# A change to a kernel

A Trainium2 kernel in Tile for eight cores. Each change is traced through the code before it is run; then its result is given, and at the end why.

## The inputs

From the reference program:

~~~python
D_MODEL = 1024
BATCH = 1
SEQ = 512
DEPTH = 2
N_A_LAYERS = DEPTH // 2
N_B_LAYERS = DEPTH - N_A_LAYERS
S5_GROUP = 16
S5_GROUPS = D_MODEL // S5_GROUP
S5_STATE = 64
DT_MIN = 1e-3
DT_MAX = 1e-1
LAMBDA_RE_MAX = -1e-4
HEAD_DIM = 64
N_Q_HEADS = D_MODEL // HEAD_DIM
N_KV_HEADS = 4
Q_PER_KV = N_Q_HEADS // N_KV_HEADS
WINDOW = 128
BLOCK = 128
D_FF = 4 * D_MODEL
NORM_EPS = 1e-5
kernel_name = "yoco_s5_swa_sink_hybrid"
_drawn_inputs = setup_float32
def setup_float32(seed: int = 0) -> dict:
    key = jax.random.key(0)
    ks = jax.random.split(key, 26)
    f32 = jnp.float32
    nrm = lambda k, shape, s: jax.random.normal(k, shape, f32) * s
    G, P, GC, D = S5_GROUPS, S5_STATE, S5_GROUP, D_MODEL
    HQ = N_Q_HEADS * HEAD_DIM
    HKV = N_KV_HEADS * HEAD_DIM
    x = jax.random.normal(ks[0], (BATCH, SEQ, D), f32)
    norm_mix = 1.0 + nrm(ks[1], (DEPTH, D), 0.02)
    norm_mlp = 1.0 + nrm(ks[2], (DEPTH, D), 0.02)
    norm_kv = 1.0 + nrm(ks[3], (D,), 0.02)
    norm_final = 1.0 + nrm(ks[4], (D,), 0.02)
    s5_a_re = -0.5 + nrm(ks[5], (N_A_LAYERS, G, P), 0.01)
    s5_a_im = (jnp.pi * jnp.arange(P, dtype=f32))[None, None, :] + nrm(ks[6], (N_A_LAYERS, G, P), 0.01)
    s5_log_dt = jax.random.uniform(ks[7], (N_A_LAYERS, G), f32, math.log(DT_MIN), math.log(DT_MAX))
    s5_b_re = nrm(ks[8], (N_A_LAYERS, G, P, GC), (2.0 * GC) ** -0.5)
    s5_b_im = nrm(ks[9], (N_A_LAYERS, G, P, GC), (2.0 * GC) ** -0.5)
    s5_c_re = nrm(ks[10], (N_A_LAYERS, G, GC, P), P ** -0.5)
    s5_c_im = nrm(ks[11], (N_A_LAYERS, G, GC, P), P ** -0.5)
    s5_d = nrm(ks[12], (N_A_LAYERS, D), 1.0)
    s5_w_glu = nrm(ks[13], (N_A_LAYERS, D, 2 * D), D ** -0.5)
    s5_b_glu = nrm(ks[14], (N_A_LAYERS, 2 * D), 0.01)
    w_kv = nrm(ks[15], (D, 2 * HKV), D ** -0.5)
    b_kv = nrm(ks[16], (2 * HKV,), 0.01)
    w_q = nrm(ks[17], (N_B_LAYERS, D, HQ), D ** -0.5)
    b_q = nrm(ks[18], (N_B_LAYERS, HQ), 0.01)
    sinks = nrm(ks[19], (N_B_LAYERS, N_Q_HEADS), 0.5)
    w_o = nrm(ks[20], (N_B_LAYERS, HQ, D), HQ ** -0.5)
    b_o = nrm(ks[21], (N_B_LAYERS, D), 0.01)
    w_mlp_in = nrm(ks[22], (DEPTH, D, D_FF), D ** -0.5)
    w_mlp_out = nrm(ks[23], (DEPTH, D_FF, D), D_FF ** -0.5)
    return {"x": x, "norm_mix": norm_mix, "norm_mlp": norm_mlp, "norm_kv": norm_kv,
            "norm_final": norm_final, "s5_a_re": s5_a_re, "s5_a_im": s5_a_im,
            "s5_log_dt": s5_log_dt, "s5_b_re": s5_b_re, "s5_b_im": s5_b_im,
            "s5_c_re": s5_c_re, "s5_c_im": s5_c_im, "s5_d": s5_d, "s5_w_glu": s5_w_glu,
            "s5_b_glu": s5_b_glu, "w_kv": w_kv, "b_kv": b_kv, "w_q": w_q, "b_q": b_q,
            "sinks": sinks, "w_o": w_o, "b_o": b_o, "w_mlp_in": w_mlp_in,
            "w_mlp_out": w_mlp_out}
def setup_float32(seed=0):
    import zlib
    import numpy as np
    out = dict(_drawn_inputs(seed))
    spreads = {}
    factors = {'norm_mix': 6.371,
     'norm_kv': 8.0,
     'norm_final': 8.074,
     's5_a_re': 64.0,
     's5_b_glu': 8.0,
     'b_kv': 46.775,
     'b_q': 8.0,
     'sinks': 64.0,
     'b_o': 46.278}
    for name, (base, spread) in spreads.items():
        noise = np.random.default_rng([zlib.crc32(name.encode()), seed]).standard_normal(out[name].shape)
        drawn = base * np.exp(spread * noise) if base else spread * noise
        out[name] = __import__('jax').numpy.asarray(drawn.astype(out[name].dtype))
    for name, factor in factors.items():
        out[name] = (out[name] * factor).astype(out[name].dtype)
    return out
def setup_inputs():
    return {k: jnp.asarray(v).astype(jnp.bfloat16) for k, v in setup_float32(0).items()}
~~~

## The kernel

This version passes the check below.

~~~python
import numpy as np
import ml_dtypes
import concourse.bass as bass
from concourse import mybir
from concourse.kernels.custom_comms.operand import get_peer_info
from concourse.libnrt import PhysicalAddress, logical_to_physical_core_id
BF = mybir.dt.bfloat16
F32 = mybir.dt.float32
H16 = mybir.dt.float16
ALU = mybir.AluOpType
ACTF = mybir.ActivationFunctionType
AX = mybir.AxisListType
ALL = ("core_a", "core_b", "hbm")
G8 = [list(range(8))]
ENG3 = {mybir.EngineType.PE, mybir.EngineType.DVE, mybir.EngineType.Activation}
MAGIC = 12582912.0
EPS = 1e-5
TWO_PI = 6.2831853
def input_shard_spec():
    return {
        "s5_a_re": (None, ALL, None),
        "s5_a_im": (None, ALL, None),
        "s5_log_dt": (None, ALL),
        "s5_b_re": (None, ALL, None, None),
        "s5_b_im": (None, ALL, None, None),
        "s5_c_re": (None, ALL, None, None),
        "s5_c_im": (None, ALL, None, None),
        "s5_d": (None, ALL),
        "w_mlp_in": (None, None, ALL),
        "w_mlp_out": (None, ALL, None),
    }
def _consts():
    bf = ml_dtypes.bfloat16
    ident = np.eye(128, dtype=np.float32).astype(bf)
    fc = np.zeros((128, 78), np.float32)
    fc[:, 0:9] = np.arange(9)
    fc[:64, 9], fc[64:, 9] = .25, .5
    fc[:64, 10], fc[64:, 10] = .5, .75
    fc[:, 11] = .25
    fc[:64, 12], fc[64:, 12] = 1., -1.
    fc[:, 13] = TWO_PI * fc[:, 12]
    fc[:, 14:78] = np.arange(64)
    i = np.arange(64)[:, None]
    j = np.arange(192)[None, :]
    diff = i + 128 - j
    band = (diff >= 0) & (diff < 128)
    masks = np.zeros((8, 128, 192), np.float32)
    for r in range(8):
        ok = band & (64 * r - 128 + j >= 0)
        m = np.where(ok, 0.0, 1e30)
        masks[r] = np.concatenate([m, m], axis=0)
    return ident, fc, masks.reshape(1024, 192).astype(bf)
def kernel(tc, ins, outs):
    nc = tc.nc
    v_, s_, g_, t_, sy = nc.vector, nc.scalar, nc.gpsimd, nc.tensor, nc.sync
    out = outs[0]
    ident_np, fc_np, mask_np = _consts()
    ident_d = nc.inline_tensor(ident_np, name="c_ident")
    fc_d = nc.inline_tensor(fc_np, name="c_fc")
    mask_d = nc.inline_tensor(mask_np, name="c_mask")
    def bc(ap, axis, n):
        ap = ap.unsqueeze(axis)
        shp = list(ap.shape)
        shp[axis] = n
        return ap.to_broadcast(shp)
    def copyx(eng, o, i):
        if eng is s_:
            s_.copy(o, i)
        else:
            eng.tensor_copy(o, i)
    import contextlib
    with contextlib.ExitStack() as es:
        P = es.enter_context(tc.sbuf_pool(name="main", bufs=1))
        PS = es.enter_context(tc.psum_pool(name="ps", bufs=7))
        PZ = es.enter_context(tc.psum_pool(name="pz", bufs=1))
        def psum(shape, dt=F32, name="ps"):
            return PS.tile(shape, dt, tag="ps", name=name)
        def sb(shape, dt, name, tag=None):
            return P.tile(shape, dt, name=name, tag=tag or name)
        pid_s = sy.partition_id()
        pid_v = v_.partition_id()
        def place(arm):
            rank = arm.logical % 8
            phys = lambda r: logical_to_physical_core_id(arm.logical - rank + r, arm.node_id_4)
            return rank, lambda r: PhysicalAddress.from_phys(phys(r), node_id=arm.node_id_4)
        x = ins["x"]
        X1 = sb([128, 4, 1024], BF, "X1", "big")
        ar = sb([16, 128], BF, "ar")
        dr = sb([8, 128], BF, "dr")
        ldt = sb([128, 8], BF, "ldt")
        ident = sb([128, 128], BF, "ident")
        fc = sb([128, 78], F32, "fc")
        Y = sb([128, 2, 8, 16], BF, "Y")
        Cn = sb([128, 2, 2, 64], BF, "Cn")
        sy.dma_start(out=ident[:], in_=ident_d[:, :])
        for i, nm in enumerate(["s5_a_re", "s5_a_im"]):
            sy.dma_start(out=ar[8 * i:8 * i + 8, :].rearrange("g (a p) -> g a p", a=2), in_=bc(ins[nm][0], 1, 2))
        sy.dma_start(out=ldt[:], in_=ins["s5_log_dt"][0].partition_broadcast(128))
        sy.dma_start(out=fc[:], in_=fc_d[:, :])
        xv = x[0].rearrange("(k t u) d -> t k u d", t=2, u=4)
        for i, nm in enumerate(["s5_c_re", "s5_c_im"]):
            sy.dma_start(out=Cn[:, i, :, :], in_=bc(ins[nm][0].rearrange("g c p -> (g c) p"), 1, 2))
        for q in range(2):
            for t2 in range(2):
                sy.dma_start(out=X1[64 * t2:64 * t2 + 64, 2 * q:2 * q + 2, :], in_=xv[t2][:, 2 * q:2 * q + 2, :])
        for i, nm in enumerate(["s5_b_re", "s5_b_im"]):
            for d in range(2):
                g_.dma_start(out=Y[64 * d:64 * d + 64, i, :, :], in_=ins[nm][0].rearrange("g p c -> p g c"))
        sy.dma_start(out=dr[:].rearrange("g (t c) -> g t c", t=8), in_=bc(ins["s5_d"][0].rearrange("(g c) -> g c", c=16), 1, 8))
        gm = sb([128, 128], BF, "gm")
        sy.dma_start(out=gm[:], in_=ins["norm_mix"][0, bass.ds(pid_s * 128, 128)].partition_broadcast(128))
        wglu = sb([128, 8, 2048], BF, "wglu", "W")
        xr = sb([64, 1024], BF, "xr")
        NV = 48
        vec = sb([NV, 128], BF, "vec")
        brow = sb([1, 3600], BF, "brow")
        mask = sb([128, 192], BF, "mask")
        rows = lambda ap: ap.rearrange("(m p) -> m p", p=128)
        small = [
            (xr[:], x[0, bass.ds(pid_s * 64, 64), :]),
            (brow[:, 0:2048], ins["s5_b_glu"][:, :]),
            (vec[8:24, :], ins["norm_mlp"][:, :].rearrange("l (m p) -> (l m) p", p=128)),
            (vec[0:8, :], rows(ins["norm_mix"][1])),
            (vec[24:32, :], rows(ins["norm_kv"][:])),
            (vec[32:40, :], rows(ins["b_o"][0])),
            (vec[40:48, :], rows(ins["norm_final"][:])),
        ]
        late_small = [
            (brow[:, 2048:2560], ins["b_kv"][:].unsqueeze(0)),
            (brow[:, 2560:3584], ins["b_q"][:, :]),
            (brow[:, 3584:3600], ins["sinks"][:, :]),
            (mask[:], mask_d[bass.ds(pid_s * 128, 128), :]),
        ]
        for kc in range(8):
            sy.dma_start(out=wglu[:, kc, :], in_=ins["s5_w_glu"][0, kc * 128:kc * 128 + 128, :])
            if kc < 7:
                sy.dma_start(out=small[kc][0], in_=small[kc][1])
        win, wout = [], []
        win0 = sb([128, 8, 512], BF, "win0")
        def load_in(l, wi, trig=None, qs=(0, 1)):
            for q in qs:
                d = sy.dma_start(out=wi[:, 4 * q:4 * q + 4, :],
                                 in_=ins["w_mlp_in"][l, 512 * q:512 * q + 512, :].rearrange("(a p) f -> p a f", p=128))
                if trig is not None:
                    after(d, trig)
            if qs[0] == 0:
                win.append(wi)
        def load_out(l, wo, trig, qs=(0, 1)):
            for q in qs:
                d = sy.dma_start(out=wo[:, 2 * q:2 * q + 2, :],
                                 in_=ins["w_mlp_out"][l, 256 * q:256 * q + 256, :].rearrange("(a p) f -> p a f", p=128))
                after(d, trig)
            if qs[0] == 0:
                wout.append(wo)
        load_in(0, win0, None, (0,))
        wkv = sb([128, 8, 512], BF, "wkv")
        def behind(op, first):
            tc.add_manual_dep(op.ins, first.ins.name,
                              mybir.DependencyInfo(mybir.DependencyClass.NoSync, mybir.DependencyReason.SCHED_ONLY), reason="order")
            return op
        def load_kv(k0, k1, trig=None):
            d = sy.dma_start(out=wkv[:, k0:k1, :], in_=ins["w_kv"][128 * k0:128 * k1, :].rearrange("(a p) f -> p a f", p=128))
            if trig is not None:
                after(d, trig)
        wq = sb([128, 8, 1024], BF, "wq")
        W2 = sb([128, 16384], BF, "W2", "W")
        wo_ = W2[:, 0:8192].rearrange("p (a f) -> p a f", a=8)
        def after(dma, trig):
            tc.add_manual_dep(dma.ins, trig.ins.name,
                              mybir.DependencyInfo(mybir.DependencyClass.Sync, mybir.DependencyReason.DATA), reason="pace")
        wqr = W2[:, 8192:16384].rearrange("p (a f) -> p a f", a=8)
        def load_q(q, trig):
            after(sy.dma_start(out=wqr[:, 2 * q:2 * q + 2, :],
                               in_=ins["w_q"][0, 256 * q:256 * q + 256, :].rearrange("(a p) f -> p a f", p=128)), trig)
        def load_o(q, trig):
            if True:
                after(sy.dma_start(out=wo_[:, 4 * q:4 * q + 4, :],
                                   in_=ins["w_o"][0, 512 * q:512 * q + 512, :].rearrange("(a p) f -> p a f", p=128)), trig)
        tt = lambda o, a, b, op: v_.tensor_tensor(out=o, in0=a, in1=b, op=op)
        gt = lambda o, a, b, op: g_.tensor_tensor(out=o, in0=a, in1=b, op=op)
        tw = sb([128, 4], F32, "tw")
        preload = lambda i, src, fn: s_.activation(tw[:, i:i + 1], src, fn, scale=0.0)
        ones = sb([128, 128], BF, "ones")
        hones = sb([128, 128], H16, "hones")
        id2 = sb([128, 64], H16, "id2")
        pz = PZ.tile([128, 512], F32, name="pz")
        def warm(n):
            for _ in range(n):
                t_.matmul(pz[:].rearrange("p (a b) -> p a b", a=4), lhsT=ident[:], rhs=bc(ones[:], 1, 4), start=True, stop=True)
        nh = sb([128, 4], F32, "nh")
        qp = sb([128, 1], F32, "qp")
        epst = sb([128, 1], F32, "epst")
        Az = sb([128, 8, 144], H16, "Az")
        Az2 = sb([128, 8, 128], H16, "Az2")
        Bp = sb([128, 8, 240], H16, "Bp")
        zc = sb([128, 8, 65], H16, "zc")
        zs = sb([128, 8, 65], H16, "zs")
        id16 = sb([128, 128], H16, "id16")
        swp = sb([128, 128], H16, "swp")
        kva = sb([128, 10, 4, 64], H16, "kva")
        s5 = tc.manual_schedule(engines=ENG3 | {mybir.EngineType.Pool})
        s5.__enter__()
        v_.memset(ones[:], 1.0)
        v_.memset(hones[:], 0.0)
        for h in range(2):
            v_.memset(hones[64 * h:64 * h + 64, 64 * h:64 * h + 64], 1.0)
        v_.memset(nh[:], -0.5)
        v_.memset(qp[:], TWO_PI / 4)
        v_.memset(epst[:], EPS)
        v_.memset(Bp[:, :, 0:112], 0.0)
        v_.memset(Bp[:, :, 128:240], 0.0)
        v_.memset(zc[:, :, 0:1], 0.0)
        r8m = sb([128, 8, 64], F32, "r8m")
        v_.memset(r8m[:, :, 0:1], 0.0)
        v_.memset(zs[:, :, 0:1], 0.0)
        v_.tensor_copy(tw[:, 3:4], ones[:, bass.ds(pid_v, 1)])
        preload(0, ones[:, 0:1], ACTF.Exp)
        hT = sb([128, 8, 64], F32, "hT")
        jv, off, oc = fc[:, 0:9], fc[:, 9:11], fc[:, 11:12]
        sg, sg2, kk = fc[:, 12:13], fc[:, 13:14], fc[:, 14:78]
        dt = sb([128, 8], F32, "dt")
        s_.activation(dt[:], ldt[:], ACTF.Exp)
        pa = psum([128, 16], BF, "pa")
        t_.transpose(pa[:], ar[:], ident[0:16, 0:16])
        v_.tensor_copy(id16[:], ident[:])
        for h in range(2):
            v_.tensor_copy(id2[64 * h:64 * h + 64, :], id16[64 * h:64 * h + 64, 64 * h:64 * h + 64])
        v_.tensor_copy(swp[:, 0:64], id16[:, 64:128])
        v_.tensor_copy(swp[:, 64:128], id16[:, 0:64])
        lre = sb([128, 8], F32, "lre")
        aim = sb([128, 8], F32, "aim")
        dsk = sb([128, 8], F32, "dsk")
        red = sb([128, 8], F32, "red")
        f = sb([128, 8], F32, "f")
        f8 = sb([128, 2, 8], F32, "f8")
        mg = sb([128, 160], F32, "mg")
        an = sb([128, 160], F32, "an")
        rn = sb([128, 160], F32, "rn")
        lgj = lambda t: t[:, 0:144].rearrange("p (l g j) -> p l g j", l=2, g=8)
        jb = bc(bc(jv, 1, 2), 2, 8)
        v_.tensor_scalar(out=lre[:], in0=pa[:, 0:8], scalar1=-1e-4, scalar2=None, op0=ALU.min)
        v_.tensor_copy(aim[:], pa[:, 8:16])
        tt(red[:], lre[:], dt[:], ALU.mult)
        v_.scalar_tensor_tensor(out=f[:], in0=aim[:], scalar=0.15915494309189535, in1=dt[:], op0=ALU.mult, op1=ALU.mult)
        v_.tensor_scalar(out=f8[:, 0], in0=f[:], scalar1=8.0, scalar2=None, op0=ALU.mult)
        v_.tensor_scalar(out=f8[:, 1], in0=f8[:, 0], scalar1=MAGIC, scalar2=MAGIC, op0=ALU.add, op1=ALU.subtract)
        tt(f8[:, 0], f8[:, 0], f8[:, 1], ALU.subtract)
        a2 = sb([128, 8, 64], F32, "a2")
        rc = sb([128, 512], F32, "rc")
        rs_ = sb([128, 512], F32, "rs_")
        a2f = a2[:].rearrange("p g k -> p (g k)")
        gt(a2[:], bc(kk, 1, 8), bc(f8[:, 0], 2, 64), ALU.mult)
        tt(lgj(mg), jb, bc(bc(red[:], 1, 2), 3, 9), ALU.mult)
        v_.tensor_copy(mg[:, 144:160].rearrange("p (a g) -> p a g", a=2), bc(red[:], 1, 2))
        s_.activation(mg[:], mg[:], ACTF.Exp)
        preload(1, mg[:, 0:1], ACTF.Sin)
        g_.tensor_copy(r8m[:, :, 1:64], bc(lgj(mg)[:, 0, :, 8], 2, 63))
        ss = sb([128, 4], F32, "ss")
        junk = sb([128, 1024], BF, "junk", "part0")
        def square(u):
            s_.activation(junk[:], X1[:, u, :], ACTF.Square, accum_out=ss[:, u:u + 1])
        tt(lgj(an), jb, bc(bc(f[:], 1, 2), 3, 9), ALU.mult)
        tt(lgj(an), lgj(an), bc(bc(off, 2, 8), 3, 9), ALU.add)
        v_.tensor_scalar(out=an[:, 144:152], in0=f[:], scalar1=0.25, scalar2=None, op0=ALU.add)
        v_.tensor_copy(an[:, 152:160], f[:])
        v_.tensor_scalar(out=rn[:], in0=an[:], scalar1=MAGIC, scalar2=MAGIC, op0=ALU.add, op1=ALU.subtract)
        tt(an[:], an[:], rn[:], ALU.subtract)
        s_.activation(an[:], an[:], ACTF.Sin, scale=TWO_PI)
        ka = sb([128, 6, 8], F32, "ka")
        tt(ka[:, 0], lre[:], lre[:], ALU.mult)
        tt(ka[:, 1], aim[:], aim[:], ALU.mult)
        tt(ka[:, 0], ka[:, 0], ka[:, 1], ALU.add)
        v_.reciprocal(ka[:, 0], ka[:, 0])
        v_.tensor_scalar(out=rs_[:], in0=a2f, scalar1=MAGIC, scalar2=MAGIC, op0=ALU.add, op1=ALU.subtract)
        tt(rs_[:], a2f, rs_[:], ALU.subtract)
        pc = psum([128, 2, 128], BF, "pc")
        for i in range(2):
            t_.transpose(pc[:, i, :], Cn[:, i].rearrange("p a b -> p (a b)"), ident[:])
        pdk = psum([128, 8], BF, "pdk")
        t_.transpose(pdk[:], dr[:], ident[0:8, 0:8])
        CT = sb([128, 2, 8, 16], BF, "CT")
        for u in range(4):
            square(u)
            if u == 0:
                s_.copy(CT[:].rearrange("p a g c -> p a (g c)"), pc[:])
        s_.copy(dsk[:], pdk[:])
        s_.activation(rc[:], rs_[:], ACTF.Abs)
        s_.activation(rs_[:], rs_[:], ACTF.Sin, scale=sg2)
        s_.activation(rc[:], rc[:], ACTF.Sin, scale=-TWO_PI, bias=qp[:])
        L = sb([128, 160], F32, "L")
        tt(L[:], an[:], mg[:], ALU.mult)
        Lv = lgj(L)
        c1, s1 = L[:, 144:152], L[:, 152:160]
        Am = sb([128, 8, 9, 16], H16, "Am")
        At = sb([128, 8, 9, 16], H16, "At")
        stt = v_.scalar_tensor_tensor
        stt(out=ka[:, 1], in0=c1, scalar=-1.0, in1=lre[:], op0=ALU.add, op1=ALU.mult)
        tt(ka[:, 2], s1, aim[:], ALU.mult)
        stt(out=ka[:, 4], in0=c1, scalar=-1.0, in1=aim[:], op0=ALU.add, op1=ALU.mult)
        tt(ka[:, 3], s1, lre[:], ALU.mult)
        tt(ka[:, 1], ka[:, 1], ka[:, 2], ALU.add)
        tt(ka[:, 3], ka[:, 3], ka[:, 4], ALU.subtract)
        stt(out=ka[:, 4], in0=ka[:, 1], scalar=sg, in1=ka[:, 0], op0=ALU.mult, op1=ALU.mult)
        stt(out=ka[:, 5], in0=ka[:, 3], scalar=sg, in1=ka[:, 0], op0=ALU.mult, op1=ALU.mult)
        E = sb([128, 2, 8, 8], F32, "E")
        Et = sb([128, 2, 8, 8], F32, "Et")
        kb = lambda i: bc(bc(ka[:, i], 1, 2), 3, 8)
        Lr = Lv[:, :, :, 7::-1]
        tt(E[:], Lr, kb(4), ALU.mult)
        tt(Et[:], Lr, kb(5), ALU.mult)
        tt(E[:, 0], E[:, 0], Et[:, 1], ALU.add)
        tt(E[:, 1], E[:, 1], Et[:, 0], ALU.subtract)
        VT = sb([128, 8, 8, 16], H16, "VT")
        Vt = sb([128, 8, 8, 16], H16, "Vt", "part3")
        tt(Vt[:], bc(Y[:, 1], 2, 8), bc(E[:, 1], 3, 16), ALU.mult)
        tt(VT[:], bc(Y[:, 0], 2, 8), bc(E[:, 0], 3, 16), ALU.mult)
        tt(VT[:], VT[:], Vt[:], ALU.add)
        rsx = sb([128, 4], F32, "rsx")
        gt(At[:], bc(CT[:, 1], 2, 9), bc(Lv[:, 1], 3, 16), ALU.mult)
        g_.tensor_scalar(out=ss[:], in0=ss[:], scalar1=1.0 / 1024, scalar2=EPS, op0=ALU.mult, op1=ALU.add)
        gt(rsx[:], ss[:], nh[:], ALU.pow)
        gt(Am[:], bc(CT[:, 0], 2, 9), bc(Lv[:, 0], 3, 16), ALU.mult)
        for i in range(10):
            t_.matmul(pz[:].rearrange("p (a b) -> p a b", a=4), lhsT=CT[:, 0].rearrange("p g c -> p (g c)"), rhs=bc(ones[:], 1, 4), start=True, stop=True)
        pv_ = psum([128, 8, 128], H16, "pv")
        for g in range(8):
            t_.transpose(pv_[:, g, :], VT[:, g].rearrange("p t c -> p (t c)"), id16[:])
        V = sb([128, 8, 128], H16, "V")
        for h in range(2):
            s_.copy(V[:, 4 * h:4 * h + 4], pv_[:, 4 * h:4 * h + 4])
        rh = sb([128, 2, 512], H16, "rh")
        s_.copy(rh[:, 0], rc[:])
        s_.copy(rh[:, 1], rs_[:])
        preload(2, rc[:, 0:1], ACTF.Gelu_apprx_tanh)
        warm(4)
        un = sb([128, 8, 4, 16], H16, "un")
        for u in range(4):
            stt(out=un[:, :, u, :], in0=X1[:, u, bass.ds(pid_v * 128, 128)].rearrange("p (g c) -> p g c", c=16),
                scalar=rsx[:, u:u + 1], in1=gm[:].rearrange("p (g c) -> p g c", c=16), op0=ALU.mult, op1=ALU.mult)
        pu = psum([128, 8, 64], H16, "pu")
        for g in range(8):
            for t2 in range(2):
                h = slice(64 * t2, 64 * t2 + 64)
                t_.transpose(pu[h, g, :], un[h, g].rearrange("p u c -> p (u c)"), id16[h, h])
        U = sb([128, 8, 64], H16, "U")
        azv = Az[:].rearrange("p g (j c) -> p g j c", c=16)
        gt(azv[:, 0:4], Am[:, 0:4], At[:, 0:4], ALU.add)
        v_.tensor_copy(U[:], pu[:])
        tt(azv[:, 4:8], Am[:, 4:8], At[:, 4:8], ALU.add)
        Ud = sb([128, 8, 64], H16, "Ud")
        gt(Ud[:], U[:], bc(dsk[:], 2, 64), ALU.mult)
        p1 = psum([128, 8, 64], F32, "p1")
        p2 = psum([128, 8, 64], F32, "p2")
        for g in range(8):
            t_.matmul(p1[:, g, :], lhsT=V[:, g, :], rhs=U[:, g, :], start=True, stop=True)
        for g in range(8):
            t_.matmul(p2[0:64, g, :], lhsT=V[:, g, 64:128], rhs=U[:, g, :], start=True, stop=True)
            t_.matmul(p2[64:128, g, :], lhsT=V[:, g, 0:64], rhs=U[:, g, :], start=True, stop=True)
        v_.tensor_copy(Bp[:, :, 112:128], VT[:, :, 7, :])
        w1 = sb([128, 512], H16, "w1")
        w2 = sb([128, 512], H16, "w2")
        tt(w1[:], p1[:].rearrange("p g k -> p (g k)"), rc[:], ALU.mult)
        tt(w2[:], p2[:].rearrange("p g k -> p (g k)"), rs_[:], ALU.mult)
        tt(w1[:], w1[:], w2[:], ALU.add)
        z = sb([128, 512], H16, "z")
        v_.tensor_tensor_scan(out=z[:], data0=r8m[:].rearrange("p g k -> p (g k)"), data1=w1[:], initial=0.0,
                              op0=ALU.mult, op1=ALU.add)
        tt(zc[:, :, 1:65], z[:].rearrange("p (g k) -> p g k", g=8), rh[:, 0].rearrange("p (g k) -> p g k", g=8), ALU.mult)
        tt(zs[:, :, 1:65], z[:].rearrange("p (g k) -> p g k", g=8), rh[:, 1].rearrange("p (g k) -> p g k", g=8), ALU.mult)
        MT = sb([128, 8, 128], H16, "MT")
        for q in (1, 0):
            ps2 = psum([128, 4, 128], F32, "ps2")
            t_.matmul(ps2[:], lhsT=swp[:], rhs=Az[:, 4 * q:4 * q + 4, 16:144], start=True, stop=True)
            s_.copy(Az2[:, 4 * q:4 * q + 4, :], ps2[:])
            pm = psum([128, 4, 128], F32, "pm")
            for g4 in range(4):
                g = 4 * q + g4
                for tp in range(8):
                    t_.matmul(pm[:, g4, 16 * tp:128], lhsT=Bp[:, g, 112 - 16 * tp:240 - 16 * tp],
                              rhs=Az[:, g, 0:128 - 16 * tp], start=(tp == 0), stop=(tp == 7), skip_group_check=True)
            s_.copy(MT[:, 4 * q:4 * q + 4, :], pm[:])
        py = psum([128, 4, 128], F32, "py")
        terms = [(lambda g: Ud[:, g, :], lambda g: id16[:]), (lambda g: zc[:, g, 0:64], lambda g: Az[:, g, 16:144]),
                 (lambda g: zs[:, g, 0:64], lambda g: Az2[:, g]), (lambda g: U[:, g, :], lambda g: MT[:, g, :])]
        for i, (lt, rt_) in enumerate(terms):
            for g4 in range(4):
                for gh in range(2):
                    g = gh * 4 + g4
                    t_.matmul(py[64 * gh:64 * gh + 64, g4, :], lhsT=lt(g), rhs=rt_(g), start=(i == 0 and g4 == 0), stop=(i == 3),
                              skip_group_check=True)
        yg = sb([128, 8, 4, 16], H16, "yg")
        s_.activation(yg[:].rearrange("p t g c -> p g t c"), py[:].rearrange("p g (t c) -> p g t c", c=16), ACTF.Gelu_apprx_tanh)
        ysb = sb([128, 8, 64], H16, "ysb")
        yv = ysb[:].rearrange("p s (k t) -> p t (s k)", t=8)
        for b in range(2):
            pt = psum([128, 4, 64], H16, f"pt{b}")
            for t in range(4 * b, 4 * b + 4):
                for gh in range(2):
                    h = slice(64 * gh, 64 * gh + 64)
                    t_.transpose(pt[h, t - 4 * b, :], yg[h, t].rearrange("p g c -> p (g c)"), id16[h, h])
            copyx(s_ if b == 0 else v_, yv[:, 4 * b:4 * b + 4, :], pt[:])
        px = psum([128, 8, 64], BF, "px")
        for m in range(8):
            t_.transpose(px[:, m, :], xr[:, 128 * m:128 * m + 128], ident[0:64, 0:64])
        s_.copy(hT[:], px[:])
        pvec = psum([128, NV], BF, "pvec")
        t_.transpose(pvec[:], vec[0:NV, :], ident[0:NV, 0:NV])
        vc = sb([128, NV], F32, "vc")
        s_.copy(vc[:], pvec[:])
        gmix1, gmlp, gkv, bo, gfin = vc[:, 0:8], [vc[:, 8:16], vc[:, 16:24]], vc[:, 24:32], vc[:, 32:40], vc[:, 40:48]
        s5.__exit__(None, None, None)
        ya = sb([128, 8, 64], H16, "ya")
        with tc.collective(replica_groups=G8, shared_outs=[ya[:]], sems=1) as cc:
            n = cc.remote_dma_broadcast_einops(ya[:], ysb[:], remote_sem=cc.sems[0], rearrange="R p S f -> S p R f")
            trig = cc.last_trigger
            cc.wait_inc(cc.sems[0], n, acquire=[ya[:]])
        for _ in range(5):
            t_.matmul(pz[:], lhsT=id16[:], rhs=ysb[:].rearrange("p a b -> p (a b)"), start=True, stop=True)
        load_in(0, win0, trig, (1,))
        load_kv(2, 4, trig)
        sqs = sb([128, 8, 64], BF, "sqs")
        class Stats:
            def __init__(self):
                self.ps = psum([128, 64], F32, "pms")
            def piece(self, m0, m1):
                self.square(m0, m1)
                self.sum(m0, m1)
            def square(self, m0, m1):
                return s_.activation(sqs[:, m0:m1], hT[:, m0:m1], ACTF.Square)
            def sum(self, m0, m1):
                for m in range(m0, m1):
                    t_.matmul(self.ps[:], lhsT=ones[:], rhs=sqs[:, m, :], start=(m == 0), stop=(m == 7))
            def done(self):
                ms = P.tile([128, 64], F32, name="ms", tag="ms", bufs=2)
                v_.tensor_scalar(out=ms[:], in0=self.ps[:], scalar1=1.0 / 1024, scalar2=EPS, op0=ALU.mult, op1=ALU.add)
                return ms
        def mlp(l, produce, post, loads=None, late=None, more=lambda i: None, perm=lambda kc: None, mid=lambda trig: None, close=lambda: None):
            hg = P.tile([128, 4, 2, 64], H16, name=f"hg{l}", tag="hg")
            ag = [P.tile([128, 8, 2, 64], H16, name=f"ag{l}{q}", tag=f"ag{q}") for q in range(4)]
            with tc.collective(replica_groups=G8, shared_outs=[a[:] for a in ag], sems=4) as cc:
                for q in range(4):
                    produce(q)
                    tt(hg[:, q], hT[:, 2 * q:2 * q + 2, :], bc(gmlp[l][:, 2 * q:2 * q + 2], 2, 64), ALU.mult)
                    n = cc.remote_dma_broadcast_einops(ag[q][:], hg[:, q], remote_sem=cc.sems[q], repeat="R p k f -> S p R k f")
                    cc.wait_inc(cc.sems[q], n, acquire=[ag[q][:]])
                    if q == 2:
                        trig = cc.last_trigger
            if l == 1:
                for _ in range(6):
                    t_.matmul(pz[:, 0:256], lhsT=id16[:], rhs=hg[:, 0:2].rearrange("p a k f -> p (a k f)"), start=True, stop=True)
            close()
            if loads:
                loads(trig, cc.last_trigger)
            st = Stats()
            for q in range(4):
                last = st.square(2 * q, 2 * q + 2)
            if l == 0:
                after(s_.preload_act_table_set("natural_log_exp_and_others"), last)
            act = [P.tile([128, 512], BF, name=f"act{l}{m}", tag=f"act{m}") for m in range(4)]
            pu_ = [psum([128, 512], F32, f"up{l}{m}") for m in range(4)]
            for q in range(4):
                order = [(k, m) for k in range(2) for m in range(4)] if q < 3 else [(k, m) for m in range(4) for k in range(2)]
                for k, m in order:
                    t_.matmul(pu_[m][:].rearrange("p (r t) -> p r t", r=8), lhsT=win[l][:, 2 * q + k, 128 * m:128 * m + 128],
                              rhs=ag[q][:, :, k, :], start=(q == 0 and k == 0), stop=(q == 3 and k == 1))
            man = tc.manual_schedule(engines=ENG3)
            man.__enter__()
            rms = sb([128, 64], F32, f"rms{l}")
            for m in range(4):
                rl = P.tile([128, 512], H16, name="rl", tag="rl", bufs=2)
                s_.activation(rl[:], pu_[m][:], ACTF.Relu)
                tt(act[m][:], rl[:], rl[:], ALU.mult)
            st.sum(0, 8)
            blocks = ((0, 3), (3, 5), (5, 7), (7, 8))
            part = [P.tile([128, b1 - b0, 512], BF, name=f"part{l}{b0}", tag=f"part{b0}") for b0, b1 in blocks]
            red_ = [P.tile([128, 8, b1 - b0, 64], BF, name=f"red{l}{b0}", tag=f"red{b0}") for b0, b1 in blocks]
            with tc.collective(replica_groups=G8, shared_outs=[r[:] for r in red_], sems=4) as cc:
                def down(pd, n, m, c0, c1):
                    t_.matmul(pd[:], lhsT=wout[l][:, m, 128 * n:128 * n + 128], rhs=act[m][:, c0:c1], start=(m == 0), stop=(m == 3))
                first = [psum([128, 512], F32, "pd") for n in range(2)]
                for ms_ in ((0, 1), (2,), (3,)):
                    for n in range(2):
                        for m in ms_:
                            down(first[n], n, m, 0, 512)
                for n2, (b0, b1) in enumerate(blocks):
                    for n in range(b0, b1):
                        for c0, c1 in ((0, 512),) if n < 7 else ((0, 256), (256, 512)):
                            if n < 2:
                                pd = first[n]
                            else:
                                pd = psum([128, c1 - c0], F32, "pd")
                                for m in range(4):
                                    down(pd, n, m, c0, c1)
                            copyx(s_ if n % 2 and c1 != 256 else v_, part[n2][:, n - b0, c0:c1], pd[:])
                        perm(n)
                        if n == 0:
                            v_.reciprocal(rms[:], st.done()[:])
                    k = cc.remote_dma_broadcast_einops(red_[n2][:], part[n2][:], remote_sem=cc.sems[n2],
                                                       rearrange="R p n (S t) -> S p R n t")
                    cc.wait_inc(cc.sems[n2], k, acquire=[red_[n2][:]])
                    if n2 == 0:
                        mid(cc.last_trigger)
                trig = cc.last_trigger
            if late:
                late(trig)
            psm = {}
            def total(n2):
                b0, b1 = blocks[n2]
                psm[b0] = psum([128, b1 - b0, 64], F32, "psm")
                for r in range(8):
                    t_.matmul(psm[b0][:], lhsT=ident[:], rhs=red_[n2][:, r], start=(r == 0), stop=(r == 7))
            tms = {}
            def scale(m0, m1):
                tms[m0] = P.tile([128, m1 - m0, 64], F32, name=f"tm{m0}", tag=f"tm{m0}")
                tt(tms[m0][:], psm[m0][:], bc(rms[:], 1, m1 - m0), ALU.mult)
            def add(m0, m1, f=tt):
                f(hT[:, m0:m1, :], hT[:, m0:m1, :], tms[m0][:], ALU.add)
            pool = lambda *a: behind(gt(*a), trig)
            total(0)
            scale(0, 3)
            add(0, 3)
            total(1)
            scale(3, 5)
            add(3, 5, pool)
            post[0](0, 3)
            total(2)
            scale(5, 7)
            post[0](3, 5, pool)
            total(3)
            scale(7, 8)
            add(5, 7)
            add(7, 8)
            post[0](5, 7)
            post[0](7, 8)
            more(0)
            post[1](0, 3)
            post[1](3, 5)
            post[1](5, 7)
            post[1](7, 8)
            more(1)
            man.__exit__(None, None, None)
        th = sb([128, 8, 64], F32, "th")
        def glu(q):
            sl = slice(2 * q, 2 * q + 2)
            pgat = psum([128, 2, 64], F32, "pgat")
            pval = psum([128, 2, 64], F32, "pval")
            for pp, off in ((pgat, 1024), (pval, 0)):
                for i in range(2):
                    c = off + 128 * (2 * q + i)
                    t_.matmul(pp[:, i, :], lhsT=brow[0:1, c:c + 128], rhs=ones[0:1, 0:64], start=(i == 0), stop=False, skip_group_check=True)
                for i in range(2):
                    c = off + 128 * (2 * q + i)
                    for kc in range(8):
                        t_.matmul(pp[:, i, :], lhsT=wglu[:, kc, c:c + 128], rhs=ya[:, kc, :],
                                  start=False, stop=(kc == 7), skip_group_check=True)
            s_.activation(th[:, sl], pgat[:], ACTF.Tanh, scale=0.5)
            v_.scalar_tensor_tensor(out=th[:, sl], in0=th[:, sl], scalar=1.0, in1=pval[:], op0=ALU.add, op1=ALU.mult)
            v_.scalar_tensor_tensor(out=hT[:, sl], in0=th[:, sl], scalar=0.5, in1=hT[:, sl], op0=ALU.mult, op1=ALU.add)
        hk = sb([128, 8, 64], H16, "hk")
        hq = sb([128, 8, 64], H16, "hq")
        at = {}
        def kv_scale(m0, m1, f=tt):
            f(hk[:, m0:m1], hT[:, m0:m1], bc(gkv[:, m0:m1], 2, 64), ALU.mult)
            if m0 == 0:
                at["st"] = Stats()
                at["pk"] = psum([128, 4, 64], F32, "pk")
            at["st"].square(m0, m1)
        def kv_mm(m0, m1):
            pk = at["pk"]
            for kc in range(m0, m1):
                for m in range(4):
                    t_.matmul(pk[:, m, :], lhsT=wkv[:, kc, 128 * m:128 * m + 128], rhs=hk[:, kc, :],
                              start=(m == 0 and kc == 0), stop=False, skip_group_check=True)
            at["st"].sum(m0, m1)
        def q_hn(m0, m1, f=tt):
            sl = slice(m0, m1)
            f(hq[:, sl], hT[:, sl], bc(gmix1[:, sl], 2, 64), ALU.mult)
        def q_kc(kc):
            if kc == 0:
                at["pq"] = psum([128, 2, 4, 64], F32, "pq")
            for m in range(8):
                t_.matmul(at["pq"][:, m // 4, m % 4, :], lhsT=wq[:, kc, 128 * m:128 * m + 128], rhs=hq[:, kc, :],
                          start=(m == 0 and kc == 0), stop=False, skip_group_check=True)
        def q_more(i):
            if i == 0:
                q_hn(0, 4, gt)
                q_hn(4, 8)
            else:
                for kc in range(3):
                    q_kc(kc)
        bq = sb([1, 8, 128], BF, "bq")
        pair = lambda ap: ap.rearrange("p (a r m d) -> p a m r d", a=2, r=2, m=4)
        unpair = lambda ap: ap.rearrange("p (a m r d) -> p a m r d", a=2, r=2, m=4)
        m8 = sb([128, 8, 194], BF, "m8")
        def mid_loads(trig, last):
            load_out(0, sb([128, 4, 1024], BF, "wout0"), trig)
            for q in range(4):
                load_q(q, trig)
            for o, i in late_small:
                after(sy.dma_start(out=o, in_=i), trig)
            load_kv(0, 2, trig)
            load_kv(4, 6, trig)
            for kc in range(2):
                after(g_.tensor_copy(unpair(wq[:, kc, :]), pair(wqr[:, kc, :])), last)
        def late_work(trig):
            load_o(0, trig)
            psk = psum([128, 8], F32, "psk")
            for h in range(2):
                t_.matmul(psk[64 * h:64 * h + 64, :], lhsT=ones[0:1, 0:64],
                          rhs=brow[0:1, 3584:3600].rearrange("o (m r) -> r o m", r=2)[h], start=True, stop=True)
            g_.memset(kva[:, 0:2], 0.0)
            g_.tensor_copy(m8[:, :, 0:192], bc(mask[:], 1, 8))
            g_.memset(m8[:, :, 193:194], 1e30)
            s_.mul(m8[:, :, 192], psk[:], -1.0)
            s_.copy(unpair(bq[:].rearrange("p m d -> p (m d)")), pair(brow[:, 2560:3584]))
        def perm_q(n):
            if n < 6:
                copyx(v_ if n % 2 else s_, unpair(wq[:, n + 2, :]), pair(wqr[:, n + 2, :]))
        mlp(0, glu, (kv_scale, kv_mm), mid_loads, late_work, q_more, perm_q,
            lambda trig: load_kv(6, 8, trig))
        pk = at["pk"]
        man = tc.manual_schedule(engines=ENG3)
        man.__enter__()
        lms = sb([128, 64], F32, "lms")
        s_.activation(lms[:], at["st"].ps[:], ACTF.Ln, scale=1.0 / 1024, bias=epst[:])
        irs = sb([1, 64], H16, "irs")
        s_.activation(irs[:], lms[0:1, :], ACTF.Exp, scale=0.5)
        rs = sb([128, 64], F32, "rs")
        s_.activation(rs[:], lms[:], ACTF.Exp, scale=-0.5)
        for m in range(4):
            t_.matmul(pk[:, m, :], lhsT=brow[0:1, 2048 + 128 * m:2176 + 128 * m], rhs=irs[:], start=False, stop=True, skip_group_check=True)
        kvm = sb([128, 4, 64], H16, "kvm")
        tt(kvm[:], pk[:], bc(rs[:], 1, 4), ALU.mult)
        man.__exit__(None, None, None)
        shake = sb([1, 4], H16, "shake")
        with tc.collective(replica_groups=G8, shared_outs=[kva[:], shake[:]], sems=2) as cc:
            for arm in tc.SwitchCoreId([mybir.EngineType.Pool]):
                rank, pa = place(arm)
                for r in range(rank, min(rank + 3, 8)):
                    to = get_peer_info(arm.pa, pa(r))
                    cc.remote_dma(kva[:, 2 + rank], kvm[:], remote_sem=cc.sems[0], pid=to.peer_pid, routing_id=to.peer_routing_id,
                                  dma_engine_mask=to.peer_dma_mask)
                n = sum(get_peer_info(pa(r), arm.pa).peer_dma_mask.bit_count() for r in range(max(rank - 2, 0), rank + 1))
                cc.wait_inc(cc.sems[0], n, acquire=[kva[:]])
            passed = cc.remote_sem_update_broadcast(cc.sems[1]).ins
            cc.wait_inc(cc.sems[1], passed.remote_sem_inc(), acquire=[shake[:]])
        man = tc.manual_schedule(engines=ENG3)
        man.__enter__()
        qT = sb([128, 2, 4, 64], H16, "qT")
        for kc in range(3, 8):
            q_kc(kc)
        pq = at["pq"]
        for m in range(8):
            t_.matmul(pq[:, m // 4, m % 4, :], lhsT=bq[0:1, m, :], rhs=irs[:], start=False, stop=True, skip_group_check=True)
        kw = sb([128, 2, 3, 64], H16, "kw")
        vw = sb([128, 2, 3, 64], H16, "vw")
        psc, nm, pr, dn, dg = {}, {}, {}, {}, {}
        vw1 = sb([128, 2, 128], H16, "vw1")
        vw2 = sb([128, 2, 128], H16, "vw2")
        def scores(jj):
            for c, j in ((0, 2 * jj), (0, 2 * jj + 1), (1, 2 * jj), (1, 2 * jj + 1)):
                hh = slice(64 * (j % 2), 64 * (j % 2) + 64)
                t_.matmul(psc[j][:, c, 0:192], lhsT=qT[hh, j // 2, 2 * c:2 * c + 2, :].rearrange("p a t -> p (a t)"),
                          rhs=kw[hh, j // 2].rearrange("p s t -> p (s t)"), start=False, stop=True, skip_group_check=True)
        def smax(j):
            nm[j] = sb([128, 2], F32, f"nm{j}")
            v_.tensor_reduce(out=nm[j][:], in_=psc[j][:], axis=AX.X, op=ALU.min)
            pr[j] = sb([128, 2, 194], H16, f"pr{j}")
            dn[j] = sb([128, 2], F32, f"dn{j}")
            for c in range(2):
                s_.activation(pr[j][:, c, :], psc[j][:, c, :], ACTF.Exp, bias=nm[j][:, c:c + 1], scale=-1.0,
                              accum_out=dn[j][:, c:c + 1])
        def snorm(j):
            v_.reciprocal(dn[j][:], dn[j][:])
            dg[j] = sb([128, 2, 64], H16, f"dg{j}")
            gt(dg[j][:], bc(id2[:], 1, 2), bc(dn[j][:], 2, 64), ALU.mult)
        pps, pos, p1s, p2s = {}, {}, {}, {}
        def ptrans(j):
            pp = pps[j] = psum([128, 2, 2, 128], H16, f"pp{j}")
            for c in range(2):
                t_.transpose(pp[:, 0, c, :], pr[j][:, c, 0:128], id16[:])
                t_.transpose(pp[:, 1, c, :], pr[j][:, c, 64:192], id16[:])
        def pcopy(j, eng):
            pp = pps[j]
            p1s[j] = sb([128, 2, 128], H16, f"p1s{j}")
            p2s[j] = sb([128, 2, 128], H16, f"p2s{j}")
            v_.tensor_copy(p1s[j][:], pp[:, 0])
            copyx(eng, p2s[j][64:128], pp[64:128, 1])
        oT = sb([128, 8, 64], H16, "oT")
        def pv(j):
            pos[j] = psum([128, 2, 2, 64], F32, f"po{j}")
            po = pos[j][:, 0]
            t_.matmul(pos[j][:, 1], lhsT=hones[:], rhs=dg[j][:], start=True, stop=True)
            vt, vs = j // 2, slice(64 * (j % 2), 64 * (j % 2) + 64)
            for k in range(2):
                for h2 in range(2):
                    hh = slice(64 * h2, 64 * h2 + 64)
                    w, p = (vw1[:, vt, vs], p1s[j][:, :, hh]) if k == 0 else (vw2[64:128, vt, vs], p2s[j][64:128, :, hh])
                    t_.matmul(po[hh], lhsT=w, rhs=p, start=(k == 0), stop=(k == 1), skip_group_check=True)
        rb = [sb([128, 2, 64], F32, f"rb{j}") for j in range(4)]
        def rbc(j, eng):
            copyx(eng, rb[j][:], pos[j][:, 1])
        def mul(j):
            tt(oT[:, 2 * j:2 * j + 2, :], pos[j][:, 0], rb[j][:], ALU.mult)
        po2 = {}
        def oacc(ms_, qs=range(4)):
            for q in qs:
                if q not in po2:
                    po2[q] = psum([128, 2, 64], F32, f"po2{q}")
                for i in range(2):
                    n = 2 * q + i
                    for m in ms_:
                        t_.matmul(po2[q][:, i, :], lhsT=wo_[:, m, 128 * n:128 * n + 128], rhs=oT[:, m, :],
                                  start=(m == 0 and i == 0), stop=(m == 7), skip_group_check=True)
        for j in range(4):
            psc[j] = psum([128, 2, 194], F32, f"sc{j}")
            t_.matmul(psc[j][:].rearrange("p c k -> p (c k)"), lhsT=ident[:], rhs=m8[:, 2 * j:2 * j + 2, :].rearrange("p c k -> p (c k)"),
                      start=True, stop=False, skip_group_check=True)
        for jj in range(2):
            q_done = stt(out=qT[:, jj], in0=pq[:, jj], scalar=-0.125, in1=bc(rs[:], 1, 4), op0=ALU.mult, op1=ALU.mult)
        win_kv = kva[:, bass.ds(pid_v, 3)].rearrange("p s m t -> p m s t")
        v_.tensor_copy(kw[:], win_kv[:, 0:2])
        load_o(1, q_done)
        load_in(1, W2[:, 8192:12288].rearrange("p (a f) -> p a f", a=8), q_done)
        for jj in range(2):
            scores(jj)
        pvt = psum([128, 2, 2, 128], H16, "pvt")
        v_.tensor_copy(vw[:], win_kv[:, 2:4])
        for vt in range(2):
            for i in range(2):
                t_.transpose(pvt[:, vt, i, :], vw[:, vt, i:i + 2, :].rearrange("p s j -> p (s j)"), id16[:])
        warm(4)
        smax(0)
        smax(1)
        v_.tensor_copy(vw1[:], pvt[:, :, 0, :])
        v_.tensor_copy(vw2[64:128], pvt[64:128, :, 1, :])
        ptrans(0)
        warm(1)
        smax(2)
        snorm(0)
        pcopy(0, v_)
        ptrans(1)
        pv(0)
        smax(3)
        snorm(1)
        pcopy(1, v_)
        ptrans(2)
        pv(1)
        rbc(0, v_)
        snorm(2)
        mul(0)
        pcopy(2, s_)
        ptrans(3)
        pv(2)
        snorm(3)
        rbc(1, v_)
        pcopy(3, s_)
        mul(1)
        oacc((0, 1), (0,))
        pv(3)
        rbc(2, s_)
        mul(2)
        rbc(3, s_)
        oacc((2, 3, 4, 5), (0,))
        mul(3)
        hb = sb([128, 8, 64], F32, "hb", "th")
        g_.tensor_tensor(out=hb[:], in0=hT[:], in1=bc(bo, 2, 64), op=ALU.add)
        def oproj(q):
            oacc(range(8) if q else (6, 7), (q,))
            tt(hT[:, 2 * q:2 * q + 2], hb[:, 2 * q:2 * q + 2], po2[q][:], ALU.add)
        hf = sb([128, 8, 64], H16, "hf")
        fin = {}
        def fin_scale(m0, m1, f=tt):
            s_.activation(sqs[:, m0:m1], hT[:, m0:m1], ACTF.Square)
            f(hf[:, m0:m1], hT[:, m0:m1], bc(gfin[:, m0:m1], 2, 64), ALU.mult)
        def fin_mm(m0, m1):
            if m0 == 0:
                fin["pfs"] = [psum([128, 1], F32, f"pfs{h}") for h in range(2)]
                fin["pf"] = [psum([128, 4, 128], H16, f"pf{h}") for h in range(2)]
            for m in range(m0, m1):
                for h in range(2):
                    t_.matmul(fin["pfs"][h][64 * h:64 * h + 64, :], lhsT=sqs[:, m, :], rhs=ones[:, 0:1], start=(m == 0), stop=(m == 7))
                h = m // 4
                t_.transpose(fin["pf"][h][64 * h:64 * h + 64, m % 4, :], hf[:, m, :], id16[:])
        og = sb([128, 8, 512], BF, "og", "big")
        def last_loads(trig, last):
            load_out(1, W2[:, 12288:16384].rearrange("p (a f) -> p a f", a=4), trig)
            after(g_.memset(og[:], 0.0), last)
        mlp(1, oproj, (fin_scale, fin_mm), last_loads, close=lambda: man.__exit__(None, None, None))
        rf = sb([128, 1], F32, "rf")
        for h in range(2):
            hh = slice(64 * h, 64 * h + 64)
            s_.activation(rf[hh, :], fin["pfs"][h][hh, :], ACTF.Ln, scale=1.0 / 1024, bias=epst[hh, :])
        s_.activation(rf[:], rf[:], ACTF.Exp, scale=-0.5)
        of = sb([128, 512], BF, "of")
        for h in range(2):
            hh = slice(64 * h, 64 * h + 64)
            src = fin["pf"][h][hh].rearrange("p a b -> p (a b)")
            if h == 0:
                v_.tensor_scalar(out=of[hh], in0=src, scalar1=rf[hh], scalar2=None, op0=ALU.mult)
            else:
                s_.mul(of[hh], src, rf[hh])
        for h in range(2):
            sy.dma_start(out=out[0, 0:64, 512 * h:512 * h + 512], in_=of[64 * h:64 * h + 64, :])
        with tc.collective(replica_groups=G8, shared_outs=[og[:]], sems=4) as cc:
            for arm in tc.SwitchCoreId([mybir.EngineType.Pool]):
                rank, pa = place(arm)
                to = get_peer_info(arm.pa, pa(0))
                for i in range(4):
                    sl = slice(32 * i, 32 * i + 32)
                    cc.remote_dma(og[sl, rank], of[sl], remote_sem=cc.sems[i], pid=to.peer_pid, routing_id=to.peer_routing_id,
                                  dma_engine_mask=to.peer_dma_mask)
                if rank == 0:
                    n = sum(get_peer_info(pa(r), pa(0)).peer_dma_mask.bit_count() for r in range(8))
                    for i in range(4):
                        cc.wait_inc(cc.sems[i], n, acquire=[og[32 * i:32 * i + 32]])
        for i in range(4):
            h, t0 = i // 2, 32 * (i % 2)
            (s_ if i % 2 else sy).dma_start(out=out[0].rearrange("(s t) f -> t s f", t=64)[t0:t0 + 32, 1:8, 512 * h:512 * h + 512],
                                            in_=og[32 * i:32 * i + 32, 1:8])
~~~

## The check

Each version is built for the chip and then run in the instruction-level simulator with its race detector on. The run must end, and the outputs must be finite and agree with the reference within bounds. A version can fail by a data race, a semaphore race, a deadlock, NaN or inf, wrong values, a read of memory that it has not written, or a refusal by the build. The simulator fills memory that was never written with NaN and refuses most reads of bytes that still belong to an earlier tile. Tile gives a tile its slot at its first write; tiles of one tag take their slots in the order in which the code first writes them, while other ready work may be reordered; a deadlock over slots is found when the kernel is built.

## Change 1, to the kernel above

~~~diff
--- before.py
+++ after.py
@@ -100,15 +100,19 @@
         xv = x[0].rearrange("(k t u) d -> t k u d", t=2, u=4)
         for i, nm in enumerate(["s5_c_re", "s5_c_im"]):
             sy.dma_start(out=Cn[:, i, :, :], in_=bc(ins[nm][0].rearrange("g c p -> (g c) p"), 1, 2))
+        gm = sb([128, 128], BF, "gm")
+        gmt = sb([8, 128], BF, "gmt")
+        gsl = ins["norm_mix"][0, bass.ds(pid_s * 128, 128)]
         for q in range(2):
             for t2 in range(2):
                 sy.dma_start(out=X1[64 * t2:64 * t2 + 64, 2 * q:2 * q + 2, :], in_=xv[t2][:, 2 * q:2 * q + 2, :])
+            if q == 0:
+                sy.dma_start(out=gm[:], in_=gsl.partition_broadcast(128))
         for i, nm in enumerate(["s5_b_re", "s5_b_im"]):
             for d in range(2):
                 g_.dma_start(out=Y[64 * d:64 * d + 64, i, :, :], in_=ins[nm][0].rearrange("g p c -> p g c"))
         sy.dma_start(out=dr[:].rearrange("g (t c) -> g t c", t=8), in_=bc(ins["s5_d"][0].rearrange("(g c) -> g c", c=16), 1, 8))
-        gm = sb([128, 128], BF, "gm")
-        sy.dma_start(out=gm[:], in_=ins["norm_mix"][0, bass.ds(pid_s * 128, 128)].partition_broadcast(128))
+        sy.dma_start(out=gmt[:].rearrange("g (t c) -> g t c", t=8), in_=bc(gsl.rearrange("(g c) -> g c", c=16), 1, 8))
         wglu = sb([128, 8, 2048], BF, "wglu", "W")
         xr = sb([64, 1024], BF, "xr")
         NV = 48
@@ -220,6 +224,7 @@
         sg, sg2, kk = fc[:, 12:13], fc[:, 13:14], fc[:, 14:78]
         dt = sb([128, 8], F32, "dt")
         s_.activation(dt[:], ldt[:], ACTF.Exp)
+        Yg = sb([128, 2, 8, 16], H16, "Yg")
         pa = psum([128, 16], BF, "pa")
         t_.transpose(pa[:], ar[:], ident[0:16, 0:16])
         v_.tensor_copy(id16[:], ident[:])
@@ -276,14 +281,11 @@
         pc = psum([128, 2, 128], BF, "pc")
         for i in range(2):
             t_.transpose(pc[:, i, :], Cn[:, i].rearrange("p a b -> p (a b)"), ident[:])
-        pdk = psum([128, 8], BF, "pdk")
-        t_.transpose(pdk[:], dr[:], ident[0:8, 0:8])
         CT = sb([128, 2, 8, 16], BF, "CT")
         for u in range(4):
             square(u)
             if u == 0:
                 s_.copy(CT[:].rearrange("p a g c -> p a (g c)"), pc[:])
-        s_.copy(dsk[:], pdk[:])
         s_.activation(rc[:], rs_[:], ACTF.Abs)
         s_.activation(rs_[:], rs_[:], ACTF.Sin, scale=sg2)
         s_.activation(rc[:], rc[:], ACTF.Sin, scale=-TWO_PI, bias=qp[:])
@@ -310,33 +312,38 @@
         tt(Et[:], Lr, kb(5), ALU.mult)
         tt(E[:, 0], E[:, 0], Et[:, 1], ALU.add)
         tt(E[:, 1], E[:, 1], Et[:, 0], ALU.subtract)
+        drg = sb([8, 128], BF, "drg")
         VT = sb([128, 8, 8, 16], H16, "VT")
         Vt = sb([128, 8, 8, 16], H16, "Vt", "part3")
-        tt(Vt[:], bc(Y[:, 1], 2, 8), bc(E[:, 1], 3, 16), ALU.mult)
-        tt(VT[:], bc(Y[:, 0], 2, 8), bc(E[:, 0], 3, 16), ALU.mult)
+        tt(Vt[:], bc(Yg[:, 1], 2, 8), bc(E[:, 1], 3, 16), ALU.mult)
+        tt(VT[:], bc(Yg[:, 0], 2, 8), bc(E[:, 0], 3, 16), ALU.mult)
         tt(VT[:], VT[:], Vt[:], ALU.add)
         rsx = sb([128, 4], F32, "rsx")
+        gt(Yg[:], Y[:], bc(gm[:].rearrange("p (g c) -> p g c", c=16), 1, 2), ALU.mult)
         gt(At[:], bc(CT[:, 1], 2, 9), bc(Lv[:, 1], 3, 16), ALU.mult)
         g_.tensor_scalar(out=ss[:], in0=ss[:], scalar1=1.0 / 1024, scalar2=EPS, op0=ALU.mult, op1=ALU.add)
         gt(rsx[:], ss[:], nh[:], ALU.pow)
         gt(Am[:], bc(CT[:, 0], 2, 9), bc(Lv[:, 0], 3, 16), ALU.mult)
         for i in range(10):
             t_.matmul(pz[:].rearrange("p (a b) -> p a b", a=4), lhsT=CT[:, 0].rearrange("p g c -> p (g c)"), rhs=bc(ones[:], 1, 4), start=True, stop=True)
-        pv_ = psum([128, 8, 128], H16, "pv")
+        V = sb([128, 8, 128], H16, "V")
+        pv_ = [psum([128, 4, 128], H16, f"pv{h}") for h in range(2)]
         for g in range(8):
-            t_.transpose(pv_[:, g, :], VT[:, g].rearrange("p t c -> p (t c)"), id16[:])
-        V = sb([128, 8, 128], H16, "V")
+            t_.transpose(pv_[g // 4][:, g % 4, :], VT[:, g].rearrange("p t c -> p (t c)"), id16[:])
         for h in range(2):
-            s_.copy(V[:, 4 * h:4 * h + 4], pv_[:, 4 * h:4 * h + 4])
+            s_.copy(V[:, 4 * h:4 * h + 4], pv_[h][:])
+        pdk = psum([128, 8], F32, "pdk")
+        t_.matmul(pdk[:], lhsT=drg[:], rhs=ident[0:8, 0:8], start=True, stop=True)
         rh = sb([128, 2, 512], H16, "rh")
         s_.copy(rh[:, 0], rc[:])
         s_.copy(rh[:, 1], rs_[:])
         preload(2, rc[:, 0:1], ACTF.Gelu_apprx_tanh)
-        warm(4)
+        warm(1)
+        gt(drg[:], dr[:], gmt[:], ALU.mult)
         un = sb([128, 8, 4, 16], H16, "un")
         for u in range(4):
-            stt(out=un[:, :, u, :], in0=X1[:, u, bass.ds(pid_v * 128, 128)].rearrange("p (g c) -> p g c", c=16),
-                scalar=rsx[:, u:u + 1], in1=gm[:].rearrange("p (g c) -> p g c", c=16), op0=ALU.mult, op1=ALU.mult)
+            v_.tensor_scalar(out=un[:, :, u, :], in0=X1[:, u, bass.ds(pid_v * 128, 128)].rearrange("p (g c) -> p g c", c=16),
+                             scalar1=rsx[:, u:u + 1], scalar2=None, op0=ALU.mult)
         pu = psum([128, 8, 64], H16, "pu")
         for g in range(8):
             for t2 in range(2):
@@ -348,6 +355,7 @@
         v_.tensor_copy(U[:], pu[:])
         tt(azv[:, 4:8], Am[:, 4:8], At[:, 4:8], ALU.add)
         Ud = sb([128, 8, 64], H16, "Ud")
+        s_.copy(dsk[:], pdk[:])
         gt(Ud[:], U[:], bc(dsk[:], 2, 64), ALU.mult)
         p1 = psum([128, 8, 64], F32, "p1")
         p2 = psum([128, 8, 64], F32, "p2")
~~~

### Trace

1. The hunks, in order.
   - Loads: `gm` moves up between the two `X1` halves. New `gmt` [8,128] BF is loaded from `gsl` in the same layout as `dr`.
   - New tile `Yg` [128,2,8,16] H16 is declared after the `dt` Exp.
   - The early `pdk` transpose and the early `dsk` copy are removed.
   - New tile `drg` [8,128] BF. The `Vt` and `VT` products now read `Yg` in place of `Y`. A Pool product `gt(Yg[:], Y[:], ...)` is added.
   - `pv_` splits into two PSUM tiles of tag "ps". `pdk` becomes an F32 matmul of `drg` with `ident`. `warm(4)` becomes `warm(1)`. `gt(drg[:], dr[:], gmt[:], ALU.mult)` is added. `un` drops the `gm` factor and becomes a `tensor_scalar`.
   - `s_.copy(dsk[:], pdk[:])` moves to just before `Ud`.

2. The loads. `gsl` is 128 elements at `pid_s * 128`. `gm` gets them on all 128 partitions. `gmt` uses `bc(gsl.rearrange("(g c) -> g c", c=16), 1, 8)`, which is [8,8,16], against `gmt[:].rearrange("g (t c) -> g t c", t=8)`, also [8,8,16]. The shapes match. Both are issued from `sy`, so the register `pid_s` belongs to the issuing engine. Both are plain BF to BF, with no cast. Space grows by about 256 + 512 + 256 bytes per partition for `gmt`, `Yg` and `drg`; this is small.

3. The algebra. Formerly `un` = x · rsx · gm, where channel (g, c) carries gm. U has c on its partitions, and V is built from B with c on the same axis, so scaling B by gm at [g, c] equals scaling U for that path. `bc(gm[:].rearrange("p (g c) -> p g c", c=16), 1, 2)` is [128,2,8,16], equal to `Y[:]`. The skip term becomes dsk · gm, which `drg` = dr · gmt supplies in the (t, c) layout. `Bp` takes `VT[:, :, 7, :]`, which is scaled too, so the MT term is consistent. The intended values agree.

4. Who writes `Yg` before its first read? The code order is:
   - `Yg = sb([128, 2, 8, 16], H16, "Yg")`, only a declaration;
   - `tt(Vt[:], bc(Yg[:, 1], 2, 8), bc(E[:, 1], 3, 16), ALU.mult)`, a DVE read;
   - `tt(VT[:], bc(Yg[:, 0], 2, 8), bc(E[:, 0], 3, 16), ALU.mult)`, a DVE read;
   - `tt(VT[:], VT[:], Vt[:], ALU.add)`;
   - `rsx = sb(...)`;
   - `gt(Yg[:], Y[:], ...)`, the first and only write.

   The write stands after both reads.

5. Could the different engines save it, with Pool reaching the product early while DVE is still on `E`? Dependencies come from the order in which the instructions are traced. A read traced with no earlier write gets no read-after-write edge. The later write gets a write-after-read edge on the reads, so Pool's product must wait until `Vt` and `VT` have read `Yg`. The region between `s5.__enter__()` and `s5.__exit__` is a manual schedule over PE, DVE, Activation and Pool, so neither engine's own stream exchanges these lines to repair the order. Nothing makes DVE wait for Pool here; the edge runs the other way.

6. Is there another writer of those bytes under that name? The printed text has none: the `Y` DMAs write `Y`, and tag "Yg" is used once, with `bufs=1`. So 512 bytes per partition of a tile with no first write are read. A tile gets its slot at its first write, so at the read the tile has no contents of its own. In memory it is NaN fill or another tile's bytes. This holds on every core and every schedule.

7. The same question for `drg`. `t_.matmul(pdk[:], lhsT=drg[:], rhs=ident[0:8, 0:8], start=True, stop=True)` stands after the V copies. `gt(drg[:], dr[:], gmt[:], ALU.mult)` stands after `warm(1)`, later. Again the only writer follows the reader. PE would take unwritten bytes and pass them through `pdk`, `dsk` and `Ud` into `py`. This is a second instance of the same fault, later in the chain.

8. PSUM slots. Tag "ps" has 7 buffers. The first writes run pa, pc, pv0, pv1, pdk, pu, p1, then p2 as the eighth, which takes pa's slot. pa's readers are the early `lre` and `aim` lines, long finished. ps2 then takes pc's slot, released by the CT copy, and pm takes pv0's, released by the first V copy. `pdk` is released by `s_.copy(dsk[:], pdk[:])`, which precedes the `Az2` copies on ACT. No slot cycle appears.

9. Banks and operands. Each `pv_` half is 4·128·2 = 1024 bytes, within a bank, and the fp16 transpose writes unit-step runs of even length starting on 4-byte boundaries, the form the Trainium skill gives as landing right in PSUM. `pdk` F32 [128,8] is 32 bytes; K = 8 on both operands, M = 128, N = 8, so the shapes are legal. The Pool products have only SBUF operands, which keeps Pool away from PSUM.

10. The moved `dsk` copy: ACT writes `dsk` after the `pdk` matmul in code, and Pool reads it in `gt(Ud[:], ...)` on the next line, so that pair is ordered. `rsx` is written by Pool before the `un` lines. ACT waits only for PE here, and PE's `pu` transposes wait for DVE's `un`; no circle forms.

11. Weighing. The read of `Yg` by the `Vt` product comes first and is certain; the read of `drg` by PE follows. If the simulator let the read through, NaN would spread into VT, but the read itself is the earlier event. A builder refusing a tile with no slot is the lesser alternative. The forecast is that the version fails with a read of memory never written.

Verdict before the run: it reads memory that it has not written, or goes out of bounds (chance of passing: 3 in 100).

### Result

The version read memory that it had not written, or went out of bounds.

~~~text
concourse.bass_interp.WorkerFailure: Worker process crashed during simulation: 1 (exit code 1), 2 (exit code 1), 3 (exit code 1), 4 (exit code 1), 5 (exit code 1), 6 (exit code 1), 7 (exit code 1), 8 (exit code 1)
Worker 1 raised RuntimeError: Attempt to read data for sbuf tensor Yg_196 (id: 43) accessed memory that's uninitialized
(The other workers' errors are in this exception's `raised`, and on stderr.)
~~~

## Trying a fix

Step 4 found this fault: `Yg_196` in the message is the tile `Yg`, read by the `Vt` product before its only writer is traced. Step 7 names the same slip in `drg`. Each Pool product must precede its first reader, so both lines move up.

~~~diff
--- before.py
+++ after.py
@@ -316,9 +316,9 @@
         VT = sb([128, 8, 8, 16], H16, "VT")
         Vt = sb([128, 8, 8, 16], H16, "Vt", "part3")
+        gt(Yg[:], Y[:], bc(gm[:].rearrange("p (g c) -> p g c", c=16), 1, 2), ALU.mult)
         tt(Vt[:], bc(Yg[:, 1], 2, 8), bc(E[:, 1], 3, 16), ALU.mult)
         tt(VT[:], bc(Yg[:, 0], 2, 8), bc(E[:, 0], 3, 16), ALU.mult)
         tt(VT[:], VT[:], Vt[:], ALU.add)
         rsx = sb([128, 4], F32, "rsx")
-        gt(Yg[:], Y[:], bc(gm[:].rearrange("p (g c) -> p g c", c=16), 1, 2), ALU.mult)
         gt(At[:], bc(CT[:, 1], 2, 9), bc(Lv[:, 1], 3, 16), ALU.mult)
         g_.tensor_scalar(out=ss[:], in0=ss[:], scalar1=1.0 / 1024, scalar2=EPS, op0=ALU.mult, op1=ALU.add)
@@ -333,4 +333,5 @@
         for h in range(2):
             s_.copy(V[:, 4 * h:4 * h + 4], pv_[h][:])
+        gt(drg[:], dr[:], gmt[:], ALU.mult)
         pdk = psum([128, 8], F32, "pdk")
         t_.matmul(pdk[:], lhsT=drg[:], rhs=ident[0:8, 0:8], start=True, stop=True)
@@ -340,5 +341,4 @@
         preload(2, rc[:, 0:1], ACTF.Gelu_apprx_tanh)
         warm(1)
-        gt(drg[:], dr[:], gmt[:], ALU.mult)
         un = sb([128, 8, 4, 16], H16, "un")
         for u in range(4):
~~~

Both reads now follow their writes, so DVE waits for `Yg` and PE waits for `drg`. Pool keeps its order `r8m`, `Yg`, `At`, `Am`, `drg`; none of these waits for the `V` transposes or `pdk`, so no circle forms. Space and the 7 PSUM slots are unchanged. What remains is rounding: `Yg` is fp16, while `drg` rounds the skip gain to BF once more. Both errors look small against the bounds, so a pass is likely. Chance of passing: 90 in 100.

The patched version passed the check.

The patched version passed, which confirms that the two moves together suffice; neither was run alone, and it was not run on a chip. The patch cures the fault by making each product a true predecessor of its readers, and it gives up nothing the change set out to do. By the code, `drg` could also be formed earlier, for instance before `At`, since it needs only `dr` and `gmt`.

## Why change 1 failed

The rule is that Tile draws dependencies from traced order: a read traced before the only write gains no edge on it, and the write must follow the read instead. Before the change, `Vt` and `VT` read `Y` and the transpose read `dr`; both tiles were written by DMAs traced far above.

A chip would be harmed too: by the code, `VT` and `pdk` would be formed from whatever bytes lay there, not from the products of that run (not run).

The trace in hindsight. The forecast was right. Steps 4 and 5 decided it and hold: the `Yg` product was traced after both reads, with the edge running from reads to write. The first result settles the `Yg` doubt in steps 4 to 6. It did not reach the `drg` fault of step 7, which therefore rests on the code; the patched version mends both.

To carry over. When a change inserts a new product tile between an old source and its readers, check for each new name that the bytes of every read have a write traced before that read, even when writer and reader are on different engines, since Tile draws its dependencies from traced order.
